# A change to a kernel

A Trainium2 kernel in raw Bass. Each change is traced through the code before it is run; then its result is given, and at the end why.

## The inputs

From the reference program:

~~~python
D_MODEL = 1024
BATCH = 1
SEQ = 256
DEPTH = 2
GRID_W = 64
CTX_LEN = 256
LN_EPS = 1e-5
D_CONV = 512
CONV_WIDTH = 31
N_Q_HEADS = 8
N_KV_HEADS = 2
HEAD_DIM = 64
WINDOW = 128
BLOCK = 128
ROPE_BASE = 10000.0
D_ATTN = N_Q_HEADS * HEAD_DIM
D_KV = N_KV_HEADS * HEAD_DIM
N_MLSTM_HEADS = 4
MLSTM_HEAD_DIM = 128
D_MLSTM = N_MLSTM_HEADS * MLSTM_HEAD_DIM
CHUNK = 64
N_GATE_COLS = 2 * 2 * N_MLSTM_HEADS
N_BRANCHES = 3
IN_SPLITS = (2 * D_CONV, D_ATTN, D_KV, D_KV, D_MLSTM, D_MLSTM, D_MLSTM, D_MLSTM, N_GATE_COLS, N_BRANCHES * D_MODEL)
D_IN = 2 * D_CONV + D_ATTN + 2 * D_KV + 4 * D_MLSTM + N_GATE_COLS + N_BRANCHES * D_MODEL
N_EXPERTS = 16
N_GROUPS = 4
EXPERTS_PER_GROUP = N_EXPERTS // N_GROUPS
TOP_K = 2
D_EXPERT = 512
kernel_name = "hybrid_conv_swa_mlstm_moe_dit"
_drawn_inputs = setup_inputs
def setup_inputs(seed: int = 0) -> dict:
    key = jax.random.key(seed)
    ks = iter(jax.random.split(key, 40))
    f32 = jnp.float32
    def nrm(shape, scale):
        return jax.random.normal(next(ks), shape, f32) * scale
    D = D_MODEL
    beta = (8.0 * DEPTH) ** -0.25
    f_bias = jnp.linspace(3.0, 6.0, N_MLSTM_HEADS, dtype=f32)
    ig_b = nrm((DEPTH, 2, N_MLSTM_HEADS), 0.1)
    fg_b = f_bias + nrm((DEPTH, 2, N_MLSTM_HEADS), 0.1)
    return {
        "x": nrm((BATCH, SEQ, D), 1.0),
        "c": nrm((BATCH, D), 1.0),
        "ctx": nrm((BATCH, CTX_LEN, D), 1.0),
        "c_ctx": nrm((D,), 1.0),
        "ln_in_g": 1.0 + nrm((D,), 0.02),
        "ln_in_b": nrm((D,), 0.02),
        "w_router": nrm((D, N_EXPERTS), D ** -0.5),
        "b_router": nrm((N_EXPERTS,), 0.01),
        "w_mod": nrm((DEPTH, D, 6 * D), D ** -0.5),
        "b_mod": nrm((DEPTH, 6 * D), 0.02),
        "w_in": nrm((DEPTH, D, D_IN), D ** -0.5),
        "conv_w": nrm((DEPTH, CONV_WIDTH, D_CONV), CONV_WIDTH ** -0.5),
        "conv_b": nrm((DEPTH, D_CONV), 0.02),
        "conv_ln_g": 1.0 + nrm((DEPTH, D_CONV), 0.02),
        "conv_ln_b": nrm((DEPTH, D_CONV), 0.02),
        "w_a_out": nrm((DEPTH, D_CONV, D), D_CONV ** -0.5),
        "attn_sink": nrm((DEPTH, N_Q_HEADS), 0.5),
        "w_b_out": nrm((DEPTH, D_ATTN, D), D_ATTN ** -0.5),
        "mlstm_gate_b": jnp.stack([ig_b, fg_b], axis=2),
        "mlstm_norm_g": 1.0 + nrm((DEPTH, D_MLSTM), 0.02),
        "w_c_out": nrm((DEPTH, D_MLSTM, D), D_MLSTM ** -0.5),
        "w_out": nrm((DEPTH, D, D), beta * D ** -0.5),
        "ln1_g": 1.0 + nrm((DEPTH, D), 0.02),
        "ln1_b": nrm((DEPTH, D), 0.02),
        "moe_w_gu": nrm((DEPTH, N_EXPERTS, D, 2 * D_EXPERT), D ** -0.5),
        "moe_w_dn": nrm((DEPTH, N_EXPERTS, D_EXPERT, D), beta * D_EXPERT ** -0.5),
        "ln2_g": 1.0 + nrm((DEPTH, D), 0.02),
        "ln2_b": nrm((DEPTH, D), 0.02),
    }
def setup_inputs(seed=0):
    import zlib
    import numpy as np
    out = dict(_drawn_inputs(seed))
    spreads = {}
    factors = {'conv_b': 6.042,
     'conv_ln_g': 7.382,
     'conv_ln_b': 8.0,
     'attn_sink': 22.82,
     'mlstm_norm_g': 7.351}
    for name, (base, spread) in spreads.items():
        noise = np.random.default_rng([zlib.crc32(name.encode()), seed]).standard_normal(out[name].shape)
        drawn = base * np.exp(spread * noise) if base else spread * noise
        out[name] = __import__('jax').numpy.asarray(drawn.astype(out[name].dtype))
    for name, factor in factors.items():
        out[name] = (out[name] * factor).astype(out[name].dtype)
    return out
~~~

## The kernel

This version passes the check below. Parts that the changes do not touch are left out, as marked.

~~~python
from contextlib import ExitStack
import numpy as np
import concourse.bass as bass
from concourse import mybir
F32 = mybir.dt.float32
ALU = mybir.AluOpType
ACT = mybir.ActivationFunctionType
AX_X = mybir.AxisListType.X
P = 128
D = 1024
KD = D // P
DEPTH = 2
S_LAT, S_CTX = 256, 256
T = S_LAT + S_CTX
TT = T // P
# ... lines 16 to 21 left out
NE, NG, EPG, DE, TOP_K = 16, 4, 4, 512, 2
# ... lines 23 to 26 left out
K_SCALE = MH ** -0.5
# ... lines 28 to 42 left out
N_MOD = 6 * KD
# ... lines 44 to 64 left out
MOD_AT = 2 * max(len(group) for group in MOD_GROUPS[:SUMMED]) - 2
# ... lines 66 to 78 left out
    return sum(len(halves) for halves in MOD_HALVES[:g + 1])
# ... lines 80 to 89 left out
assert sum(len(halves_at_merge(0, j)) for j in range(KD)) == len(MOD_HALVES[SUMMED])
# ... lines 91 to 108 left out
def spread_copies(layer, kind, i):
    done = []
    for group in range(len(SPREAD_GATES[layer]) // SPREAD_KEPT[layer]):
        last = (SPREAD_KEPT[layer] * (group + 1) - 1, KD - 1)
# ... lines 113 to 168 left out
NORM_TILES = [TT] + [token_tiles(l) for l in range(DEPTH) for which in range(2)]
def norm_tiles(w):
    return sum(NORM_TILES[:w])
def norm_steps(w):
    return sum(tiles if x == 2 * DEPTH - 1 else tiles // 2 for x, tiles in enumerate(NORM_TILES[:w]))
# ... lines 174 to 201 left out
def psum_order():
    order = [("c",), ("prep",)]
    order += [("tr1", 0, h, k) for h in range(2) for k in FIRST_K] + [("modt", 0)]
    for l in range(DEPTH):
# ... lines 206 to 217 left out
        order += [("mv", l, 0, h) for h in range(TT // 2)]
        order += [("mv", l, 1, 0), ("mean_parts", l), ("mv", l, 1, 1), ("mean", l)]
# ... lines 220 to 230 left out
        order += [("cols", l)]
# ... lines 232 to 249 left out
        order += [("scores", l)]
        order += [("nat", l, t, c) for t in range(nt // 2 - 1, nt) for c in range(2)]
        order += [("g2", l, c) for c in range(nt) if l]
# ... lines 253 to 258 stand in the diff
        if b is None:
            b, turn = turn % ROTATED, turn + 1
        place[key] = (b, uses[b])
        uses[b] += 1
# ... lines 263 to 300 left out
def build(nc, a, out):
    order, place = psum_order()
    with ExitStack() as ctx:
        def sb(name, shape):
            return ctx.enter_context(nc.sbuf_tensor(name, shape, F32))
        H = sb("H", [P, TT, D])
# ... lines 307 to 325 left out
        before = consts[:, 1, 2 * S_LAT + 3 * P:2 * S_LAT + 4 * P]
        ident = sb("ident", [P, P])
# ... lines 328 to 343 left out
        eps = sb("eps", [P, 1])
# ... lines 345 to 347 left out
        st = sb("st", [P, TT, 12])
        mv = sb("mv", [P, TT, 2])
        sd = sb("sd", [P, TT])
        rstd = sb("rstd", [P, TT])
# ... lines 352 to 396 left out
        y_tok = [buf.rearrange("p a b -> p (a b)")[:, u * 2 * D:(u + 1) * 2 * D] for buf in (yab[:, :, :], arena[:, :, :])
                 for u in range(2)]
        routing = mqk[:, :, :].rearrange("p a b -> p (a b)")
# ... lines 400 to 410 left out
        r_pick = routing[:, o:o + 2 * TT * NE].rearrange("p (c t e) -> p c t e", c=2, t=TT)
        o += 2 * TT * NE
        r_blocks = routing[:, o:o + 2 * TT].rearrange("p (c t) -> p c t", c=2)
        o += 2 * TT
        r_place = routing[:, o:o + 2 * TT].rearrange("p (c t) -> p c t", c=2)
        assert o + 2 * TT <= 3 * D
        o = 3 * D
        table = routing[:, o:o + 3 * MAX_BLOCKS]
        o += 3 * MAX_BLOCKS
        no_row = routing[:, o:o + MAX_BLOCKS]
        o += MAX_BLOCKS
        x_row_f, y_row_f = routing[:, o:o + MAX_BLOCKS], routing[:, o + MAX_BLOCKS:o + 2 * MAX_BLOCKS]
# ... lines 423 to 436 left out
        g2_last = upad[:, :, :, :].rearrange("p a b c -> p (a b c)")[:, D:2 * D]
# ... lines 438 to 444 left out
        for x in range(2):
            staging[f"values{x}"] = values[:, x * D:(x + 1) * D]
            staging[f"context{x}"] = H[:, 2 + x, :]
        for x in range(3):
            staging[f"told{x}"] = routing[:, x * D:(x + 1) * D]
# ... lines 450 to 452 left out
        staging["bias"] = upad[:, :, :, :].rearrange("p a b c -> p (a b c)")[:, 0:D]
        staging["rows"] = upad[:, :, :, :].rearrange("p a b c -> p (a b c)")[:, D:2 * D]
# ... lines 455 to 457 left out
        ln_g, ln_b = ln_rows[:, 0:D], ln_rows[:, D:2 * D]
        def ln_rows_of(w):
            return (ln_g, ln_b) if w % 2 == 0 else g_rows
        g_rows = [qkT[:, 4:6, :].rearrange("p a b -> p (a b)"),
                  upad[:, :, :, :].rearrange("p a b c -> p (a b c)")[:, 0:D]]
# ... lines 463 to 465 left out
        mod_rows = upad[:, :, :, :].rearrange("p a b c -> p (a b c)")[:, 2 * TT * P:2 * TT * P + 512]
        upad_flat = upad[:, :, :, :].rearrange("p a b c -> p (a b c)")
        probs_buf = [[upad_flat[:, 0:T], upad_flat[:, T:2 * T]], [arena[:, 4, :], arena[:, 7, :]]]
        rden_buf = upad_flat[:, 3 * T:3 * T + 2 * P]
# ... lines 470 to 475 stand in the diff
        sum_bufs = [ln_rows[:, x * 512:(x + 1) * 512] for x in range(SUM_BUFS)]
        sum_rows = [values[:, 0:4 * 512].rearrange("p (k n) -> p k n", k=4), convT[:, :, :]]
        spread_rows = [[qkT[:, 4, :], qkT[:, 5, :], upad_flat[:, 3 * T:4 * T]],
                       [yab[:, 2 * x:2 * x + 2, S_LAT:T] for x in range(3)]]
# ... lines 480 to 485 left out
        def sem(name):
            return ctx.enter_context(nc.semaphore(name))
# ... lines 488 to 503 left out
        h_ready = sem("h_ready")
        ln_var, ln_std = sem("ln_var"), sem("ln_std")
# ... lines 506 to 534 left out
        quad_loaded = [sem(f"quad_tokens_loaded{u}") for u in range(2)]
        us_stored = [sem(f"token_rows_stored{t}") for t in range(TT)]
        route_row_loaded, routed = sem("routing_constants_loaded"), sem("slot_rows_ready")
        y_stored = [sem(f"block_output_stored{u}") for u in range(2)]
# ... lines 539 to 544 stand in the diff
        def wait_ready(eng, *key):
            eng.wait_ge(ready[place[key][0]], place[key][1] + 1)
        def wait_bank(pe, *key):
            if place[key][1] > 0:
                pe.wait_ge(drained[place[key][0]], place[key][1])
        def wait_drained(eng, *key):
            eng.wait_ge(drained[place[key][0]], place[key][1] + 1)
# ... lines 552 to 563 left out
        def drained_of(*key):
            return drained[place[key][0]]
        pairs_done = [0, len(attention_pairs(0))]
        blk_base = [sum(n_blocks[:l]) for l in range(DEPTH)]
        quad_base = [sum(n_quads[:l]) for l in range(DEPTH)]
# ... lines 569 to 578 left out
        def quads_before(l, u):
            return sum((n - 1 + u) // 2 for n in n_quads[:l])
        def stores_before(l, u):
            return sum((n + 1 - u) // 2 for n in n_blocks[:l])
# ... lines 583 to 684 left out
        def _(sp):
            def load(key):
# ... lines 687 to 717 left out
                for dst, src in pairs:
                    sp.dma_start(dst, src).then_inc(loaded[s], 16)
            def load_when_free(key):
                n = index[key]
                if key == ("a", 1, 0):
                    for t in range(2):
                        sp.wait_ge(gathered[t], 16)
                if n >= NS:
                    sp.wait_ge(stream[n - NS][1], stream[n - NS][2])
# ... lines 727 to 731 left out
            def wait_stage_free(l, name):
                if name.startswith("values") and l == 0:
                    sp.wait_ge(summed, len(MOD_HALVES[SUMMED]))
                elif name.startswith("values"):
                    wait_ready(sp, "hv", l, len(UNITS) - 1, token_tiles(l) // 2 - 1)
                elif name.startswith("context"):
                    wait_ready(sp, "tr1", l, 1, KD // 2 - 1)
                elif name == "band":
                    sp.wait_ge(s_ready, pairs_done[l] + len(attention_pairs(l)))
                elif name == "norm_g":
                    wait_head_norm(sp, l, NORMED)
                elif name.startswith("yab"):
                    wait_ready(sp, "yb", l, KD - 1)
                elif name.startswith("uT"):
                    wait_ready(sp, "nat", l, token_tiles(l) - 1, 1)
                elif name.startswith("told"):
                    wait_ready(sp, "table", l)
                elif name == "consts0":
                    wait_ready(sp, "router", l, token_tiles(l) // 2 - 1)
                elif name == "consts1":
                    wait_ready(sp, "count", l)
                elif name in ("gain", "bias"):
                    sp.wait_ge(rows_used, 2 * l + 2)
                elif name == "rows":
                    wait_ready(sp, "scores", l)
                elif l and name in ("arena2", "arena3"):
                    wait_ready(sp, *out_keys(l)[-1])
                else:
                    sp.wait_ge(quads_ready[1], quad_base[l] + 1)
                    for t in range(token_tiles(l)):
                        sp.wait_ge(us_stored[t], 16 * (l + 1))
            def stage(l, n):
# ... lines 764 to 768 left out
                else:
                    sp.wait_ge(w_loaded[(n - stages) % NX], 16 * (NE * l + 2 + (n - stages) // NX))
                sp.dma_start(staging[name], expert_parts(l)[x][e]).then_inc(w_staged[name], 16)
# ... lines 772 to 777 left out
            def load_expert(l):
                parts = expert_parts(l)
                for x in range(NX):
                    n = index[("expert", l, x // 2)]
                    if x % 2 == 0:
                        sp.wait_ge(stream[n - NS][1], stream[n - NS][2])
                    sp.dma_start(ring[:, n % NS, (x % 2) * D:(x % 2 + 1) * D], parts[x][0]).then_inc(w_loaded[x], 16)
                for n in range(STAGES_EARLY[l] + 4, N_STAGED):
                    stage(l, n)
            for dst, src in first_small:
                sp.dma_start(dst, src).then_inc(c_rows_loaded, 16)
            keys = [key for key, _, _ in stream]
            at = 0
            while at < len(keys):
# ... lines 792 to 796 left out
                else:
                    load_when_free(key)
                    at += 1
                    if key == ("yc", l, 1):
# ... lines 801 to 810 stand in the diff
                sp.wait_ge(w_loaded[x], 16 * NE * DEPTH)
        @block.gpsimd
        def _(pool):
            def load_norm_rows(w):
# ... lines 815 to 828 left out
            def dispatch_and_collect(l):
# ... lines 830 to 880 left out
                for t in range(nt if l == 0 else 0):
                    pool.wait_ge(gathered[t], 16)
# ... lines 883 to 891 left out
            pool.dma_start(ln_g, a["ln_in_g"].partition_broadcast(P)).then_inc(ln_loaded, 16)
            pool.dma_start(ln_b, a["ln_in_b"].partition_broadcast(P)).then_inc(ln_loaded, 16)
# ... lines 894 to 931 left out
        def _(pe):
            def mm(dst, lhsT, rhs, start=True, stop=True):
                return nc.tensor.matmul(dst, lhsT, rhs, start=start, stop=stop)
            def done(ins, *key):
                ins.then_inc(ready_of(*key), 1)
# ... lines 937 to 960 left out
            for l in range(DEPTH):
# ... lines 962 to 1012 left out
                def transposes(which, h, ks=range(KD // 2)):
                    pe.wait_ge(h_ready, norm_tiles(2 * l + which) + 2 * h + 2)
# ... lines 1015 to 1188 left out
                    last = nc.tensor.transpose(bank("cols", l)[:, i * 64:(i + 1) * 64], src, ident[0:64, 0:64])
# ... lines 1190 to 1239 left out
                for j in range(KD):
                    cols = (j % 2) * P
# ... lines 1242 to 1270 left out
                def transposes_of_tile(t):
                    pe.wait_ge(h_ready, norm_tiles(2 * l + 1) + t + 1)
# ... lines 1273 to 1401 left out
                def hidden_transposes(b):
# ... lines 1403 to 1409 left out
                    for q in range(QUAD):
                        rows = slice(q * CAP, (q + 1) * CAP)
                        last = mm(hidden_bank(l, b)[rows, :], hid_blk[:, b % 2, rows], ident[:, :])
                    last.then_inc(hidT_ready, 1)
                def down(b, loads):
# ... lines 1415 to 1419 left out
                    for x in range(FT):
                        pe.wait_ge(w_loaded[KD + x], loads)
                        for q in range(QUAD):
                            last = mm(down_bank(l, b)[q * CAP:(q + 1) * CAP, :],
# ... lines 1424 to 1426 left out
                def add_to_tokens(b):
                    pe.wait_ge(down_drained, base + b + 1)
                    pe.wait_ge(to_token_ready, b + 1)
                    for t in range(nt):
                        for q in range(QUAD):
                            rows = slice(q * CAP, (q + 1) * CAP)
                            last = mm(token_bank(t, q), to_token[rows, b % 2, t * P:(t + 1) * P], y_blk[rows, b % 2, :],
# ... lines 1434 to 1460 left out
                    if b < nb:
                        up(b, (6, 7), loads)
                    if b:
                        down(b - 1, loads_before)
# ... lines 1465 to 1470 stand in the diff
        def _(act):
            chain = [0]
            def link(ins):
                chain[0] += 1
                ins.then_inc(act_chain, 1)
                act.wait_ge(act_chain, chain[0])
# ... lines 1477 to 1480 left out
            f(cT[:, :, MOD_AT:MOD_AT + 2], cT[:, :, MOD_AT:MOD_AT + 2], ACT.Silu).then_inc(c_ready, 1)
            def norm_std(w, h):
                act.wait_ge(ln_var, norm_steps(w) + h + 1)
                f(sd[:, 2 * h:2 * h + 2], mv[:, 2 * h:2 * h + 2, 1], ACT.Sqrt, bias=eps[:, :]).then_inc(ln_std, 1)
# ... lines 1485 to 1490 stand in the diff
                nt = token_tiles(l)
                n = nt * P
                def keep_rows(g):
                    act.wait_ge(mod_used, mod_uses(g))
                    if g:
                        wait_ready(act, "modt", g - 1)
                    f(mod_rows, psum[MOD_BANK][:, :], ACT.Copy).then_inc(mod_kept, 1)
                if l == 0:
                    norm_std(0, 1)
                    for h in range(2):
                        for k in FIRST_K[:2]:
                            wait_ready(act, "tr1", 0, h, k)
                            f(uT[:, 2 * k:2 * k + 2, h * 256:(h + 1) * 256],
                              bank("tr1", 0, h, k)[:, :].rearrange("p (c t) -> p c t", c=2), ACT.Copy)\
                                .then_inc(drained_of("tr1", 0, h, k), 1)
# ... lines 1506 to 1508 left out
                def modulate_later_tiles():
# ... lines 1510 to 1512 left out
                    for x in range(KD // 2, KD):
                        f(uT[:, x, 0:256], uT[:, x, 0:256], ACT.Identity, bias=fold[:, 0, 1, x, 0:1],
                          scale=fold[:, 0, 0, x, 0:1]).then_inc(later_latent_ready, 1)
                def modulate(which, h, k):
# ... lines 1517 to 1520 left out
                    for c in range(2):
                        x = 2 * k + c
                        last = f(uT[:, x, h * 256:(h + 1) * 256], bank(*key)[:, c * 256:(c + 1) * 256], ACT.Identity,
                                 bias=fold[:, 2 * l + which, 1, x, h:h + 1], scale=fold[:, 2 * l + which, 0, x, h:h + 1])
                    last.then_inc(drained_of(*key), 1)
                def norm_and_modulate(which):
                    w = 2 * l + which
                    tiles = nt if which else TT
                    if w == 2 * DEPTH - 1:
# ... lines 1530 to 1535 stand in the diff
                        if h and which == 0 and w:
                            norm_std(w, 1)
                        for k in range(KD // 2):
                            modulate(which, h, k)
                        if which:
                            if h == 0:
                                if tiles > 2:
                                    norm_std(w, 1)
                                f(table_row[:, :], eps[:, :], ACT.Sigmoid)
# ... lines 1545 to 1547 left out
                            f(router_rows[:, h * 256:(h + 1) * 256], bank("router", l, h)[:, 0:256], ACT.Copy)\
                                .then_inc(drained_of("router", l, h), 1)
                def natural(t):
                    for c in range(2):
                        wait_ready(act, "nat", l, t, c)
                        f(u_nat[:, t, :].rearrange("p (k r) -> p r k", k=KD)[:, c * 64:(c + 1) * 64, :],
                          bank("nat", l, t, c)[:, :].rearrange("p (r k) -> p r k", k=KD), ACT.Copy)\
                            .then_inc(drained_of("nat", l, t, c), 1)
# ... lines 1556 to 1560 left out
                for j in range(CT):
# ... lines 1562 to 1564 left out
                    f(arena[:, 4 + j % 2, 0:n], bank("gate", l, j)[:, 0:n], ACT.Sigmoid).then_inc(drained_of("gate", l, j), 1)
                wait_ready(act, "v", l)
                f(v_tok[:, :, :], bank("v", l)[:, :].rearrange("p (t d) -> p t d", t=TT), ACT.Copy)\
                    .then_inc(drained_of("v", l), 1)
                wait_ready(act, "ig", l)
                f(gate_sums, bank("ig", l)[:, :], ACT.Copy).then_inc(drained_of("ig", l), 1)
                for t in (4, 0, 1, 2, 3):
                    w = T if t >= 4 else n
                    wait_ready(act, "qk", l, t)
                    f(qkT[:, t, 0:w], bank("qk", l, t)[:, 0:w], ACT.Copy).then_inc(drained_of("qk", l, t), 1)
# ... lines 1575 to 1580 left out
                for t in range(8):
                    w = n if t < 4 else T
                    wait_ready(act, "mqk", l, t)
                    f(mqk[:, t, 0:w], bank("mqk", l, t)[:, 0:w], ACT.Copy,
                      scale=1.0 if t < 4 else K_SCALE).then_inc(drained_of("mqk", l, t), 1)
                def conv_copy(parts):
                    wait_ready(act, parts, l)
                    f(conv_kept[parts][:, 0:n], bank(parts, l)[:, 0:n], ACT.Copy).then_inc(drained_of(parts, l), 1)
                def values(c):
                    for h in range(TT // 2):
                        wait_ready(act, "mv", l, c, h)
                        key = ("mv", l, c, h)
                        f(mv_tok[:, 2 * h:2 * h + 2, 2 * c:2 * c + 2, 0:MH],
                          bank(*key)[:, :].rearrange("p (t g d) -> p t g d", t=2, g=2), ACT.Copy)\
                            .then_inc(drained_of(*key), 1)
                        if (c, h) == (1, 0):
                            conv_copy("mean_parts")
                def output_gates(c):
                    for h in range(nt // 2):
                        key = ("mo", l, c, h)
                        wait_ready(act, *key)
                        f(mo_tok[:, 2 * h:2 * h + 2, 2 * c:2 * c + 2, :],
                          bank(*key)[:, :].rearrange("p (t g d) -> p t g d", t=2, g=2), ACT.Copy if c else ACT.Sigmoid)\
                            .then_inc(drained_of(*key), 1)
# ... lines 1605 to 1607 left out
                f(grow[0:64, 3, :], grow[0:64, 2, :], ACT.Ln, bias=1.0).then_inc(gate_l, 1)
                values(1)
                act.wait_ge(gate_m, l + 1)
                f(grow[0:64, 6, :], grow[0:64, 4, :], ACT.Exp, scale=-1.0).then_inc(gate_em, 1)
                wait_drained(act, "mean", l)
                f(sq[:, :, 0:n], convT[:, :, 0:n], ACT.Square).then_inc(sq_ready, 1)
# ... lines 1614 to 1617 left out
                f(yab[:, 0, 0:n], bank("var", l)[:, 0:n], ACT.Sqrt, bias=eps[:, :]).then_inc(drained_of("var", l), 1)
                act.wait_ge(scaled_ready, l + 1)
                for j in range(CT):
                    f(yab[:, j, 0:n], convT[:, j, 0:n], ACT.Silu, bias=smallT[:, l, N_MOD + 8 + j:N_MOD + 9 + j],
                      scale=smallT[:, l, N_MOD + 4 + j:N_MOD + 5 + j]).then_inc(ya_ready, 1)
                pairs = attention_pairs(l)
                def probs(i):
# ... lines 1625 to 1627 left out
                    for u in range(2):
                        f(probs_buf[i % 2][u][:, k0:k1], bank("S", l, i, u)[:, k0:k1], ACT.Exp, scale=A_SCALE,
                          bias=a_neg[:, i % 4, u:u + 1], accum_out=a_sum[:, (i // 2) % 2, 2 * p + u:2 * p + u + 1])\
                            .then_inc(drained_of("S", l, i, u), 1)
                    f(a_ez[:, (i // 2) % 2, 2 * p:2 * p + 2], a_z[:, i % 4, :], ACT.Exp).then_inc(p_exp, 1)
                def keep_spread(group):
# ... lines 1634 to 1636 left out
                    f(rows, src if l == 0 else src.rearrange("p (x t) -> p x t", x=2), ACT.Copy).then_inc(spread_kept, 1)
# ... lines 1638 to 1641 left out
                for i in range(len(pairs) + 4):
                    if 0 <= i - 2 < len(pairs):
# ... lines 1644 to 1648 left out
                        for u in range(2):
                            wait_ready(act, "PT", l, m, u)
                            f(pT_buf[(m // 2) % 2][:, k0 // P:k1 // P, (2 * u + p) * P:(2 * u + p + 1) * P],
                              bank("PT", l, m, u)[:, k0:k1].rearrange("p (k q) -> p k q", q=P), ACT.Copy)\
                                .then_inc(drained_of("PT", l, m, u), 1)
                    if 2 <= i < len(pairs):
                        probs(i)
                    if i % 2 == 0 and 0 <= i - 4 < len(pairs):
                        x = i // 2 - 2
                        wait_ready(act, "PV", l, x)
                        f(rden_buf, bank("PV", l, x)[:, 2 * P:4 * P], ACT.Copy).then_inc(rden_kept, 1)
# ... lines 1660 to 1664 left out
                for i in range(len(UNITS)):
# ... lines 1666 to 1671 left out
                    for s in range(TT):
                        if s < nt:
                            last = f(w_buf[:, 4 * (i % 2) + s, s * P:(s + 1) * P], tri_buf[:, i % 2, s, :], ACT.Exp,
                                     bias=gate_cols[:, s, r:r + 1])
                        for t0, t1 in scan_ranges(s, d, n):
                            last = f(w_buf[:, 4 * (i % 2) + s, t0:t1], qkT[:, i % 4, t0:t1], ACT.Exp,
                                     bias=gate_cols[:, s, r:r + 1])
# ... lines 1679 to 1690 left out
                f(hsq[:, 0:nt], hacc[:, 0:nt], ACT.Square).then_inc(hsq_ready, 1)
# ... lines 1692 to 1695 left out
                for j in range(spread, KD):
                    if j == spread + 1:
                        for h in range(NH):
                            wait_ready(act, "yc", l, h)
                            f(yc[:, h, 0:n], bank("yc", l, h)[:, 0:n], ACT.Copy).then_inc(drained_of("yc", l, h), 1)
                    if j >= gate_slots(l):
                        wait_drained(act, "yc_", l, j - gate_slots(l))
                    for b, key in enumerate(BRANCHES):
                        wait_ready(act, key, l, j)
                        f(gate_of(l, j, b), bank(key, l, j)[:, 0:n], ACT.Sigmoid)\
                            .then_inc(drained_of(key, l, j), 1)
                def gate_rows(which):
                    for c in range(nt // 2 * 2):
# ... lines 1709 to 1711 left out
                        f(dst[:, (c % 2) * 512:(c % 2 + 1) * 512], bank(*key)[:, :], ACT.Copy)\
                            .then_inc(drained_of(*key), 1)
# ... lines 1714 to 1718 left out
                f(r_sc[:, 0:nt, :], bank("scores", l)[:, 0:nt * NE].rearrange("p (t e) -> p t e", t=nt),
                  ACT.Sigmoid).then_inc(drained_of("scores", l), 1)
# ... lines 1721 to 1726 left out
                def quad_copy(p, i):
# ... lines 1728 to 1730 left out
                    f(xT_blk[:, p % 2, 4 * i:4 * i + 4, :], quad_bank(l, p, i)[:, :].rearrange("p (k t) -> p k t", k=4), ACT.Copy)\
                        .then_inc(quads_drained[i], 1)
                def hidden_copy(b):
# ... lines 1734 to 1736 left out
                    f(hT_blk[:, b % 2, :], hidden_bank(l, b), ACT.Copy).then_inc(hidT_drained, 1)
                def silu(b):
# ... lines 1739 to 1742 left out
                    f(gated_blk[:, b % 2, :], up_bank(l, b)[:, P:2 * P], ACT.Copy).then_inc(silu_ready, 1)
                def output(b):
                    act.wait_ge(down_ready, base + b + 1)
                    u = b % 2
                    if l:
                        if b >= 2:
                            act.wait_ge(block_added, QUAD * (b - 1))
                        f(y_blk[:, u, :], down_bank(l, b), ACT.Copy).then_inc(down_drained, 1)
# ... lines 1751 to 1753 left out
                    f(y_blk[:, u, :], down_bank(l, b), ACT.Copy, scale=w_slot[:, b:b + 1]).then_inc(down_drained, 1)
                f(table_row[:, :], eps[:, :], ACT.Silu)
# ... lines 1756 to 1768 left out
                if l == 0:
                    for u in range(2):
                        act.wait_ge(y_stored[u], 16 * stores_before(l + 1, u))
                    def gather_tile(t):
                        act.dma_start(y_tok[t], ys[TOP_K * QUAD * P * t:TOP_K * QUAD * P * (t + 1), :].rearrange("(p r) d -> p (r d)", p=P))\
                            .then_inc(gathered[t], 16)
                    for t in range(nt):
                        gather_tile(t)
# ... lines 1777 to 1784 stand in the diff
            chain = [0]
            def link(ins):
                chain[0] += 1
                ins.then_inc(dve_chain, 1)
                dve.wait_ge(dve_chain, chain[0])
            v.memset(wrouter[:, :, NE:], 0.0)
            v.memset(eps[:, :], EPS)
# ... lines 1792 to 1801 left out
            v.tensor_copy(cT[:, :, MOD_AT:MOD_AT + 2], bank("c")[:, 0:16].rearrange("p (c k) -> p k c", c=2))\
                .then_inc(drained_of("c"), 1)
            def statistics(t):
                v.bn_stats(st[:, t, 0:6], H[:, t, 0:512])
                link(v.bn_stats(st[:, t, 6:12], H[:, t, 512:1024]))
# ... lines 1807 to 1813 stand in the diff
                link(v.reciprocal(rstd[:, 2 * h:2 * h + 2], sd[:, 2 * h:2 * h + 2]))
                for t in pair:
                    v.tensor_scalar(H[:, t, :], H[:, t, :], mv[:, t, 0:1], rstd[:, t:t + 1], ALU.subtract, ALU.mult)\
                        .then_inc(h_ready, 1)
            def norm_tile(t):
                v.bn_aggr(mv[:, t, :], st[:, t, :]).then_inc(ln_var, 1)
                dve.wait_ge(ln_std, norm_steps(2 * DEPTH - 1) + t + 1)
                link(v.reciprocal(rstd[:, t:t + 1], sd[:, t:t + 1]))
                v.tensor_scalar(H[:, t, :], H[:, t, :], mv[:, t, 0:1], rstd[:, t:t + 1], ALU.subtract, ALU.mult)\
                    .then_inc(h_ready, 1)
            def gain_and_bias(w, t):
# ... lines 1825 to 1828 left out
                dve.wait_ge(h_ready, norm_tiles(w) + t // 2 * 2 + 2)
                link(v.scalar_tensor_tensor(H[:, t, :], H[:, t, :], ALPHA, g_row, ALU.mult, ALU.mult))
                ins = v.scalar_tensor_tensor(H[:, t, :], b_row, ALPHA, H[:, t, :], ALU.mult, ALU.add)
# ... lines 1832 to 1836 left out
            def fold_norm(w, tiles=slice(0, KD)):
                l, which = divmod(w, 2)
                sh, sc = (SH1, SC1) if which == 0 else (SH2, SC2)
                scale = modT[:, l, sc + tiles.start:sc + tiles.stop, :]
                shift = modT[:, l, sh + tiles.start:sh + tiles.stop, :]
                g, b = (lnT[:, w, i, tiles].unsqueeze(2).broadcast_to([P, tiles.stop - tiles.start, 2]) for i in range(2))
                v.tensor_tensor(fold[:, w, 0, tiles, :], scale, g, ALU.mult)
                link(v.tensor_tensor(fold[:, w, 1, tiles, :], scale, b, ALU.mult))
# ... lines 1845 to 1851 left out
            v.tensor_copy(smallT[:, :, :], prep[:, 0:120].rearrange("p (l c) -> p l c", l=DEPTH))\
                .then_inc(drained_of("prep"), 1)
# ... lines 1854 to 1857 left out
            for l in range(DEPTH):
# ... lines 1859 to 1861 left out
                def modulation(g):
                    wait_ready(dve, "modt", g)
                    group = MOD_GROUPS[g]
                    cols = bank("modt", g)[:, 0:8 * len(group)].rearrange("p (j s c) -> p j s c", j=4, c=2)
                    runs = [s for s in range(len(group)) if s == 0 or group[s][1] != group[s - 1][1] + 1]
                    for s0, s1 in zip(runs, runs[1:] + [len(group)]):
                        m, u = group[s0]
                        x = slice(4 * u, 4 * (u + s1 - s0))
                        last = v.tensor_tensor(modT[:, m, x, :].rearrange("p (s j) c -> p j s c", j=4), cols[:, :, s0:s1, :],
                                               smallT[:, m, x].rearrange("p (s j) -> p j s", j=4).unsqueeze(3)
                                               .broadcast_to([P, 4, s1 - s0, 2]), ALU.add)
                    last.then_inc(drained_of("modt", g), 1)
# ... lines 1874 to 1887 left out
                def modulate(which):
                    dve.wait_ge(folded, 2 * l + which + 2 if l or which else 1)
                    tiles = nt if which else TT
                    for h in range(tiles // 2):
                        for k in range(KD // 2):
# ... lines 1893 to 1901 left out
                            last.then_inc(drained_of(*key), 1)
# ... lines 1903 to 1907 left out
                for j in range(CT):
                    wait_ready(dve, "val", l, j)
                    wait_drained(dve, "gate", l, j)
                    v.tensor_tensor(upad[:, j, 0:streams, PAD:PAD + S_LAT],
                                    bank("val", l, j)[:, 0:n].rearrange("p (s t) -> p s t", s=streams),
                                    arena[:, 4 + j % 2, 0:n].rearrange("p (s t) -> p s t", s=streams), ALU.mult)\
                        .then_inc(drained_of("val", l, j), 1)
# ... lines 1915 to 1917 left out
                if l == 0:
                    wait_ready(dve, "taps")
                    v.tensor_copy(cwT[:, :, :, :], bank("taps")[:, 0:8 * TAPS]
                                  .rearrange("p (l j w) -> p l j w", l=DEPTH, j=CT)).then_inc(drained_of("taps"), 1)
                    wait_drained(dve, "taps")
                wait_ready(dve, "igs", l)
                v.tensor_scalar(grow[:, 7, :], bank("igs", l)[:, :], gate_bias[:, l:l + 1], None, ALU.add)\
                    .then_inc(drained_of("igs", l), 1)
# ... lines 1926 to 1979 left out
                v.tensor_tensor(convT[:, :, 0:n], convT[:, :, 0:n],
                                bank("mean", l)[:, 0:n].unsqueeze(1).broadcast_to([P, CT, n]), ALU.subtract)\
                    .then_inc(drained_of("mean", l), 1)
# ... lines 1983 to 2012 left out
                for i in range(len(pairs) + 4):
# ... lines 2014 to 2021 left out
                    if i % 2 == 0 and 0 <= i - 4 < len(pairs):
# ... lines 2023 to 2026 left out
                        v.tensor_tensor(yab[:, 4 + 2 * g:6 + 2 * g, qt * P:(qt + 1) * P],
                                        b[:, 0:2 * P].rearrange("p (j q) -> p j q", j=2),
                                        rden_buf.rearrange("p (j q) -> p j q", j=2), ALU.mult)\
                            .then_inc(drained_of("PV", l, x), 1)
                wait_ready(dve, "cols", l)
                v.tensor_copy(gate_cols[:, :, :], bank("cols", l)[:, :].rearrange("p (i r) -> p i r", i=8))\
# ... lines 2033 to 2112 left out
                def sum_half(x):
# ... lines 2114 to 2119 left out
                    for q in range(4):
                        for c in streams:
                            acc = sum_bufs[sum_of((m, u), c) % SUM_BUFS]
                            w, scale = sum_rows[at % 2][:, q, :], cT[:, 4 * half + q, MOD_AT + c:MOD_AT + c + 1]
# ... lines 2124 to 2131 left out
                for j in range(KD):
                    for b, (key, gkey) in enumerate((("ya", "bga"), ("yb", "bgb"), ("yc_", "bgc"))):
# ... lines 2134 to 2139 left out
                        v.tensor_tensor(dst, bank(key, l, j)[:, 0:n], gate_of(l, j, b), ALU.mult)\
                            .then_inc(drained_of(key, l, j), 1)
# ... lines 2142 to 2152 left out
                for key in out_keys(l):
# ... lines 2154 to 2163 left out
                    v.tensor_tensor(tmp, src, g, ALU.mult).then_inc(drained_of(*key), 1)
# ... lines 2165 to 2224 left out
                v.tensor_scalar(r_cnt[:, 0:(nt + 1) * NE], bank("count", l)[:, 0:(nt + 1) * NE], float(D_CONV), None,
                                ALU.mult).then_inc(drained_of("count", l), 1)
                wait_drained(dve, "count", l)
                total = r_cnt[:, nt * NE:(nt + 1) * NE]
# ... lines 2229 to 2265 left out
                v.tensor_tensor(in_block[:, :, 0:nt, :], from_block[:, :, 0:nt, 0:MAX_BLOCKS],
                                from_block[:, :, 0:nt, 1:step], ALU.subtract)
# ... lines 2268 to 2282 left out
                v.tensor_copy(table, bank("table", l)[:, 0:3 * MAX_BLOCKS]).then_inc(drained_of("table", l), 1)
# ... lines 2284 to 2297 left out
                for e in range(1, NE):
                    before_e = dve.value_load(blocks_to[0:1, e - 1:e], min_val=1, max_val=n_blocks[l])
                    for x in range(NX):
# ... lines 2301 to 2304 left out
                        v.tensor_copy(ring[:, n % NS, (x % 2) * D:(x % 2 + 1) * D], staging[stage_of(l, part)])\
# ... lines 2306 to 2308 left out
                def add_experts(t):
                    y = y_tok[t][:, 0:D]
                    if l:
                        dve.wait_ge(block_added, QUAD * n_blocks[l])
                        for half in range(2):
                            wait_drained(dve, "g2", l, half)
                        for q in range(QUAD):
# ... lines 2316 to 2329 stand in the diff
                            add_experts(t)
# ... lines 2331 to 2344 stand in the diff
def kernel(**inputs):
    import concourse.bacc as bacc
    from concourse.bass_utils import run_bass_kernel_spmd
    nc = bacc.Bacc("TRN2", target_bir_lowering=False, num_devices=1)
# ... lines 2349 to 2354 left out
    out = nc.dram_tensor("out", (1, S_LAT, D), F32, kind="ExternalOutput").ap()
# ... lines 2356 to 2358 left out
~~~

## The check

Each version is built for the chip and then run in the instruction-level simulator with its race detector on. The run must end, and the outputs must be finite and agree with the reference within bounds. A version can fail by a data race, a semaphore race, a deadlock, NaN or inf, wrong values, a read of memory that it has not written, or a refusal by the build. The simulator fills memory that was never written with NaN and refuses most reads of bytes that still belong to an earlier tile. The race detector takes semaphore waits and drains, with what follows from them, as order. Queue order serves between TensorE's matmuls and transposes, except in the row-tile case below; on another engine it does not order a compute instruction's write after an earlier compute instruction's read, whatever the distance. It also counts as data races, when nothing orders them, two engines on one PSUM bank and 32-partition quadrant, reads included; two matmuls from different row tiles of one tiling mode into one bank and quadrant; and two Pool instructions in which different Q7 cores both read or both write the same 16 partitions, the cores being counted from each operand's start partition. A wait on an engine's compute instruction covers its earlier compute instructions. Most reads of SBUF or PSUM bytes last written under another tensor's name are refused, padding included.

## Change 1, to the kernel above

~~~diff
--- before.py
+++ after.py
@@ -253,6 +253,7 @@
         order += [("count", l)]
         order += [("table", l)]
         order += [("g2", l, c) for c in range(nt) if l == 0]
+        order += [("ysum", l, c) for c in range(2) if l == 0]
     place, uses, turn = {}, [0] * ROTATED, 0
     for key in order:
         b = fixed_bank(key)
@@ -470,6 +471,7 @@
         pT_buf = [convT[:, :, :], arena[:, 0:4, :]]
         router_rows = upad[:, :, :, :].rearrange("p a b c -> p (a b c)")[:, 2 * TT * P:2 * TT * P + T]
         hacc = convT[:, :, :].rearrange("p t (h d) -> p t h d", h=NH)
+        unread = routing[:, 0:D]
         hsq = arena[:, 0:TT, :].rearrange("p t (h d) -> p t h d", h=NH)
         yc = qkT
         sig = mqk
@@ -539,6 +541,7 @@
         routing_steps = sem("routing_steps_done")
         to_token_ready, block_added = sem("block_to_token_ready"), sem("block_added_to_tokens")
         gathered = [sem(f"outputs_gathered{t}") for t in range(TT)]
+        experts_added, means_ready = sem("experts_added_to_tile"), sem("tile_means_ready")
         dve_chain, act_chain, out_sent = sem("dve_chain"), sem("act_chain"), sem("out_sent")
         def bank(*key):
             return psum[place[key][0]]
@@ -801,10 +804,11 @@
                         stage_early(l)
                     if key == ("out", l, 3):
                         stage_first_parts(l)
-            for t in range(2):
-                sp.wait_ge(h_ready, sum(NORM_TILES) - 1 + t)
-                sp.dma_start(out[0, t * P:(t + 1) * P, :], H[:, t, :]).then_inc(out_sent, 16)
-            sp.wait_ge(out_sent, 32)
+            for x in range(4):
+                t, cols = x // 2, slice(x % 2 * 512, x % 2 * 512 + 512)
+                sp.wait_ge(h_ready, sum(NORM_TILES) - 1 + x)
+                sp.dma_start(out[0, t * P:(t + 1) * P, cols], H[:, t, cols]).then_inc(out_sent, 16)
+            sp.wait_ge(out_sent, 64)
             for u in range(2):
                 sp.wait_ge(quad_loaded[u], 16 * quads_before(DEPTH, u))
             for x in range(NX):
@@ -1465,6 +1469,13 @@
                 pe.wait_ge(down_drained, base + nb)
                 if l == 0:
                     gate_rows(1, G2)
+                    pe.wait_ge(gathered[1], 16)
+                    for c in range(2):
+                        wait_bank(pe, "ysum", l, c)
+                        for pick in range(2):
+                            o = pick * D + c * 512
+                            last = mm(bank("ysum", l, c)[:, :], ident[:, :], y_tok[1][:, o:o + 512], pick == 0, pick == 1)
+                        done(last, "ysum", l, c)
                 else:
                     add_to_tokens(nb - 1)
         @block.scalar
@@ -1485,6 +1496,16 @@
             def norm_std_of_tile(t):
                 act.wait_ge(ln_var, norm_steps(2 * DEPTH - 1) + t + 1)
                 f(sd[:, t:t + 1], mv[:, t:t + 1, 1], ACT.Sqrt, bias=eps[:, :]).then_inc(ln_std, 1)
+            means = [0]
+            def tile_mean_and_squares(t):
+                total, squares, minus_mean = (st[:, t, x:x + 1] for x in range(3))
+                link(f(unread, H[:, t, :], ACT.Copy, accum_out=total))
+                f(mv[:, t, 0:1], total, ACT.Copy, scale=1.0 / D)
+                f(minus_mean, total, ACT.Copy, scale=-1.0 / D).then_inc(means_ready, 1)
+                means[0] += 1
+                act.wait_ge(means_ready, means[0])
+                link(f(unread, H[:, t, :], ACT.Square, bias=minus_mean, accum_out=squares))
+                return squares
             act.wait_ge(consts_set, 1)
             norm_std(0, 0)
             for l in range(DEPTH):
@@ -1530,6 +1551,10 @@
                         for t in range(tiles):
                             norm_std_of_tile(t)
                     elif w:
+                        if w == 2:
+                            act.wait_ge(experts_added, 1)
+                            squares = tile_mean_and_squares(0)
+                            link(f(mv[:, 0, 1:2], squares, ACT.Copy, scale=1.0 / D))
                         norm_std(w, 0)
                     act.wait_ge(folded, w + 2 if w else 1)
                     for h in range(tiles // 2):
@@ -1777,8 +1802,9 @@
                     act.wait_ge(rows_used, 2 * l + 2)
                     gate_rows(1)
             for t in range(2):
-                act.wait_ge(ln_var, norm_steps(2 * DEPTH) + t + 1)
-                f(sd[:, t:t + 1], mv[:, t:t + 1, 1], ACT.Sqrt, bias=eps[:, :]).then_inc(ln_std, 1)
+                act.wait_ge(experts_added, TT + t + 1)
+                squares = tile_mean_and_squares(t)
+                f(sd[:, t:t + 1], squares, ACT.Sqrt, bias=eps[:, :], scale=1.0 / D).then_inc(ln_std, 1)
         @block.vector
         def _(dve):
             v = nc.vector
@@ -1807,7 +1833,7 @@
                 return v.bn_aggr(mv[:, t, :], st[:, t, :])
             def norm_half(w, h):
                 pair = (2 * h, 2 * h + 1)
-                for t in pair:
+                for t in pair[1:] if (w, h) == (2, 0) else pair:
                     last = statistics(t)
                 last.then_inc(ln_var, 1)
                 dve.wait_ge(ln_std, norm_steps(w) + h + 1)
@@ -2316,14 +2342,24 @@
                             cols = slice(q * 2 * P, (q + 1) * 2 * P)
                             last = v.tensor_tensor(y[:, cols], token_bank(t, q), g2_last[:, cols], ALU.mult)
                         link(last)
-                        link(v.tensor_tensor(H[:, t, :], H[:, t, :], y, ALU.add))
+                        v.tensor_tensor(H[:, t, :], H[:, t, :], y, ALU.add).then_inc(experts_added, 1)
                         return
-                    dve.wait_ge(gathered[t], 16 * (l + 1))
-                    link(v.tensor_tensor(y, y, y_tok[t][:, D:2 * D], ALU.add))
                     for c in range(2):
                         wait_drained(dve, "g2", l, 2 * (t // 2) + c)
-                    link(v.tensor_tensor(y, y, g_rows[t // 2], ALU.mult))
-                    link(v.tensor_tensor(H[:, t, :], H[:, t, :], y, ALU.add))
+                    if t == 1:
+                        for c in range(2):
+                            cols = slice(c * 512, (c + 1) * 512)
+                            wait_ready(dve, "ysum", l, c)
+                            v.tensor_tensor(y[:, cols], bank("ysum", l, c)[:, :], g_rows[0][:, cols], ALU.mult)\
+                                .then_inc(drained_of("ysum", l, c), 1)
+                        for c in range(2):
+                            wait_drained(dve, "ysum", l, c)
+                    else:
+                        dve.wait_ge(gathered[t], 16 * (l + 1))
+                        link(v.tensor_tensor(y, y, y_tok[t][:, D:2 * D], ALU.add))
+                        link(v.tensor_tensor(y, y, g_rows[t // 2], ALU.mult))
+                    v.tensor_tensor(H[:, t, :], H[:, t, :], y, ALU.add).then_inc(experts_added, 1)
+                    dve.wait_ge(experts_added, t + 1)
                 if l < DEPTH - 1:
                     for h in range(nt // 2):
                         for t in (2 * h, 2 * h + 1):
@@ -2331,14 +2367,18 @@
                         norm_half(2 * l + 2, h)
             for t in range(2):
                 add_experts(t)
-                statistics(t).then_inc(ln_var, 1)
             dve.wait_ge(ln_loaded, 32 * (2 * DEPTH + 1))
             for t in range(2):
-                dve.wait_ge(ln_var, norm_steps(2 * DEPTH) + t + 1)
-                link(v.scalar_tensor_tensor(H[:, t, :], H[:, t, :], mv[:, t, 0:1], ln_g, ALU.subtract, ALU.mult))
+                dve.wait_ge(experts_added, TT + t + 1)
+                dve.wait_ge(means_ready, t + 2)
+                y = y_tok[t][:, 0:D]
+                link(v.scalar_tensor_tensor(y, H[:, t, :], mv[:, t, 0:1], ln_g, ALU.subtract, ALU.mult))
                 dve.wait_ge(ln_std, norm_steps(2 * DEPTH) + t + 1)
                 link(v.reciprocal(rstd[:, t:t + 1], sd[:, t:t + 1]))
-                v.scalar_tensor_tensor(H[:, t, :], H[:, t, :], rstd[:, t:t + 1], ln_b, ALU.mult, ALU.add).then_inc(h_ready, 1)
+                for c in range(2):
+                    cols = slice(c * 512, (c + 1) * 512)
+                    v.scalar_tensor_tensor(H[:, t, cols], y[:, cols], rstd[:, t:t + 1], ln_b[:, cols], ALU.mult, ALU.add)\
+                        .then_inc(h_ready, 1)
 INPUTS = ["x", "c", "ctx", "c_ctx", "ln_in_g", "ln_in_b", "w_router", "b_router", "w_mod", "b_mod", "w_in", "conv_w",
           "conv_b", "conv_ln_g", "conv_ln_b", "w_a_out", "attn_sink", "w_b_out", "mlstm_gate_b", "mlstm_norm_g",
           "w_c_out", "w_out", "ln1_g", "ln1_b", "moe_w_gu", "moe_w_dn", "ln2_g", "ln2_b"]
~~~

### Trace

1. Hunks in order.
 - `psum_order`: adds `("ysum", 0, 0)` and `("ysum", 0, 1)` after layer 0's four `g2` keys.
 - `unread = routing[:, 0:D]`: a new view of `mqk`.
 - Two new semaphores, `experts_added` and `means_ready`.
 - SP tail: four half-tile stores, `h_ready` targets `sum(NORM_TILES) - 1 + x`, `out_sent` 64.
 - PE, layer 0 end: identity matmuls sum the two halves of `y_tok[1]` into two banks.
 - ACT: `tile_mean_and_squares(t)`, using `st[:, t, 0:3]`, `mv[:, t, 0:1]` and `unread`; called at w == 2 for tile 0, and in the tail for tiles 0 and 1.
 - DVE `norm_half`: at (2, 0) only tile 1 gets statistics.
 - DVE `add_experts`: tile 1 of layer 0 reads PSUM; the H adds increment `experts_added`.
 - DVE tail: centred rows go to `y_tok[t]`, then two half writes of H.

2. Do the norm counts still meet? Layer 0's `g2` has indices up to `2 * (t // 2) + c` = 3, so nt = 4; the tail and `out` handle 2 tiles in layer 1. NORM_TILES is 4, 4, 4, 2, 2, sum 16. `norm_steps(2)` = 4, `norm_steps(3)` = 6, `norm_steps(4)` = 8. `norm_half(2, 0)` still increments `ln_var` once, to 5, after tile 1's `bn_aggr`; `norm_std(2, 0)` waits for 5. The tail loses its `ln_var` increments, and both waits for 9 and 10 (ACT and DVE) go with them. `ln_std` still rises to 9 and 10, the values DVE awaits.

3. `h_ready` before the tail is 14. The four half writes make it 15, 16, 17, 18 in the order t0c0, t0c1, t1c0, t1c1. SP waits for 16 - 1 + x = 15, 16, 17, 18 and takes `t = x // 2`, columns `x % 2 * 512`. They match half for half. Four DMAs give 64.

4. `experts_added`: layer 0 tiles 0 to 3 give 1 to 4, each followed by `dve.wait_ge(experts_added, t + 1)`. Layer 1 gives 5 and 6; ACT and DVE wait for `TT + t + 1` = 5, 6. `means_ready`: w == 2 gives 1, the tail gives 2 and 3; ACT waits for `means[0]` = 1, 2, 3, DVE for `t + 2` = 2, 3. Each semaphore has one incrementing engine, in order.

5. Inside `tile_mean_and_squares`: the Copy writes `total` and is linked before its readers. `mv` and `minus_mean` follow; ACT then waits on `means_ready` before Square takes `minus_mean` as bias, a [P, 1] fp32 pointer. The two writes of `unread` are separated by the link. The Trainium skill gives ACTIVATE as func(scale * in + bias) with an accumulator output, so `squares` is the sum of (x - mean)². It is linked before the variance Copy or the Sqrt with `scale=1.0 / D`. The w == 2 Copy into `mv[:, 0, 1:2]` is linked before `norm_std` reads it. Values agree with a population variance.

6. Do ACT's writes to `st` and `mv` race with older accesses? At w == 2, DVE's `bn_aggr` and `tensor_scalar` of w == 1 precede the H add that makes `experts_added` 1, and ACT waits for it. ACT's own old read of `mv[:, 0:2, 1]` is before `ln_std`, which DVE awaited before that add, so the path closes. DVE meanwhile writes `st[:, 1]` and `mv[:, 1]`, disjoint bytes. DVE's next `bn_stats` into `st[:, 0]` follows its `ln_std` wait, which follows all ACT reads. In the tail, `experts_added` 5 and 6 cover w == 3's reads of `mv` and `sd` alike.

7. H: ACT reads `H[:, 0, :]` at w == 2 after value 1; DVE overwrites it in `norm_half` only after `ln_std`, later than the linked Square. In the tail DVE and ACT both read H, which is harmless; DVE's half writes follow `ln_std`, and its own read is linked.

8. Is `unread` free? It overlaps `staging["told0"]`, the same bytes. SP stages there only after `wait_ready(sp, "table", l)`, so earlier routing content in 0:3D is dead by then. The staged rows are consumed by DVE's `v.tensor_copy(ring..., staging[...])` loop, ahead of `add_experts`. At value 1 those reads are finished, and layer 1's told DMA needs layer 1's table. Layer 1's `mqk` copies are by ACT itself after linked writes. `table` and the row fields start at 3 * D, outside. `unread` is never read.

9. `ysum` data: PE waits `gathered[1]` 16, then reads `y_tok[1]` at o = 0, 1024 for c = 0 and 512, 1536 for c = 1. That is y0 + y1 for each 512-column half, with start on pick 0 and stop on pick 1; 512 fp32 fill one bank. DVE writes `y[:, 0:512]` after ready c = 0; PE's c = 1 matmuls read 512:1024 and 1536:2048, so no overlap. The second half is written after ready c = 1. Both halves are waited by `wait_drained` before the H add. `g_rows[0]` is covered by the `g2` waits with `2 * (t // 2) + c` = 0, 1. DVE has one PSUM input, which is legal.

10. Could `ysum`'s banks still be in use by experts? PE's `pe.wait_ge(down_drained, base + nb)` precedes; the down reads by ACT are then done, and the hidden and up banks fed those downs. Rotated predecessors are handled by `wait_bank`. If a `g2` key shares a bank, ACT drains it in `gate_rows(1)` without needing tile 1 from DVE.

11. Deadlock? PE now stalls for `gathered[1]`, raised by a DMA that ACT issues after the `y_stored` waits, before ACT's w == 2 wait on `experts_added`. DVE tile 0 needs `gathered[0]` and `g2` 0 and 1, which PE issues before the new stall. No cycle appears.

12. Rotation shift: the rotated keys of layer 1 move by two slots. Among the rotated keys alone, the previous one on the same bank is always ROTATED places earlier in their own order. `fixed_bank` and the layer 1 expert bank functions are left out; whether a shifted key meets an expert bank without a wait cannot be read.

13. Tail buffers: `y_tok[t][:, 0:D]` is rewritten after `experts_added` TT + t + 1, which covers the H add that read it. `mv[:, t, 0:1]` is read after `means_ready`, whose instruction comes later on ACT than the `mv` write. In `add_experts` of layer 1, losing the link leaves only tile 1's disjoint `y` and H between; step 4's waits take its place.

14. Weighing: no fault is found in the printed lines. The riskiest new access is ACT's write of `unread` over `told0`, closed by `act.wait_ge(experts_added, 1)` and the tail's `TT + t + 1`. What remains open is the shifted bank placement of layer 1. The forecast is a pass.

Verdict before the run: it passes the check (chance of passing: 85 in 100).

### Result

The version passed the check. It also gave the right result on a Trainium2 chip.

## Why change 1 passed

A near version failed with a data race:

~~~text
RaceCondition: Single-core race (core 0)
WRITE(H) without proper synchronization with prior op READ(H) which is Activation instruction #848, but this WRITE is only synchronized with Activation instructions through #847.
Prior Instruction I-14014 : ACT Activation wait:S[tile_means_ready]>=2 out=[dt.float32@mqk_set:[[4096, 128], [1, 1024]], dt.float32@st_set+1:[[48, 128], [1, 1]]] in=[dt.float32@H_set:[[4096, 128], [1, 1024]], dt.float32@st_set+2:[[48, 128], [1, 1]], 1, 0] func=ActivationFunctionType.Square  update:S[act_chain]++1
[cut]
~~~

From that version to this one:

~~~diff
--- before.py
+++ after.py
@@ -2372,10 +2372,11 @@
                 dve.wait_ge(experts_added, TT + t + 1)
                 dve.wait_ge(means_ready, t + 2)
-                link(v.scalar_tensor_tensor(H[:, t, :], H[:, t, :], mv[:, t, 0:1], ln_g, ALU.subtract, ALU.mult))
+                y = y_tok[t][:, 0:D]
+                link(v.scalar_tensor_tensor(y, H[:, t, :], mv[:, t, 0:1], ln_g, ALU.subtract, ALU.mult))
                 dve.wait_ge(ln_std, norm_steps(2 * DEPTH) + t + 1)
                 link(v.reciprocal(rstd[:, t:t + 1], sd[:, t:t + 1]))
                 for c in range(2):
                     cols = slice(c * 512, (c + 1) * 512)
-                    v.scalar_tensor_tensor(H[:, t, cols], H[:, t, cols], rstd[:, t:t + 1], ln_b[:, cols], ALU.mult, ALU.add)\
+                    v.scalar_tensor_tensor(H[:, t, cols], y[:, cols], rstd[:, t:t + 1], ln_b[:, cols], ALU.mult, ALU.add)\
                         .then_inc(h_ready, 1)
 INPUTS = ["x", "c", "ctx", "c_ctx", "ln_in_g", "ln_in_b", "w_router", "b_router", "w_mod", "b_mod", "w_in", "conv_w",
~~~

The easiest place to break is the tail, where ACT and DVE use `H[:, t, :]` at once. `tile_mean_and_squares` puts `.then_inc(means_ready, 1)` on the `minus_mean` copy; the Square that reads H again comes after it. So DVE's `dve.wait_ge(means_ready, t + 2)` covers ACT up to that copy and not the Square.

In the near version DVE then wrote the centred row into H in place. The message names the pair's reader: the Square waiting for `tile_means_ready` >= 2 (t = 0), Activation #848, while the write to H is synchronized only through #847. The writer is not printed; it is likely the in-place `scalar_tensor_tensor`.

The passing version sends that result to `y = y_tok[t][:, 0:D]`, so both engines only read H. The first writes to H are the two column halves, after `dve.wait_ge(ln_std, norm_steps(2 * DEPTH) + t + 1)`. That increment sits on the Sqrt, which ACT issues after the Square's `link`, so it covers the Square. The new target is free: `experts_added` TT + t + 1 covers the add that read y, and `link` orders y before the halves read it.

The rule comes from the check and the message: a wait on an engine's compute instruction covers that instruction and the engine's earlier compute instructions, not later ones.

The trace in hindsight. The forecast was right. Step 7 decides it: both engines only read H, and "DVE's half writes follow `ln_std`"; step 13 closes the new target y. Step 14 ranked `unread` over `told0` as the riskiest access, while the near run shows that the tail's H was the place that broke. Recounted: `norm_steps(4)` = 8, `ln_std` 9 and 10, `h_ready` 15 to 18, `experts_added` 5 and 6, `means_ready` 2 and 3. Step 12 left open the bank placement of layer 1, and step 10 rested partly on left-out bank functions; the simulator pass settles both for the check.

To carry over. When a statistic is moved to another engine and its semaphore fires before that engine's last read of the tile, check that the waiting engine's first write to the tile stands behind a later increment, one that covers that last read.
